# A change to a kernel

A Trainium2 kernel in raw Bass. Each change is traced through the code before it is run; then its result is given, and at the end why.

## The inputs

From the reference program:

~~~python
D_MODEL = 1024
BATCH = 1
SEQ = 256
DEPTH = 2
GRID_W = 64
CTX_LEN = 256
N_MIXERS = 2
HEAD_DIM = 64
NORM_EPS = 1e-6
ATTN_SCALE = HEAD_DIM ** -0.5
A_HEADS = 16
A_KV_HEADS = 4
A_GROUP = A_HEADS // A_KV_HEADS
A_WIDTH = A_HEADS * HEAD_DIM
A_KV_WIDTH = A_KV_HEADS * HEAD_DIM
A_IN = 2 * A_WIDTH + 2 * A_KV_WIDTH
ROPE_THETA = 10000.0
ROPE_AXIS_DIM = HEAD_DIM // 2
ROPE_HALF = ROPE_AXIS_DIM // 2
Q_BLOCK = 128
B_HEADS = 16
B_WIDTH = B_HEADS * HEAD_DIM
B_IN = 4 * B_WIDTH
WIN_R = 8
WIN_C = 16
N_A_LAYERS = (DEPTH + N_MIXERS - 1) // N_MIXERS
N_B_LAYERS = DEPTH // N_MIXERS
N_HEADS = 16
HEAD_DIM_2 = D_MODEL // N_HEADS
MOBA_BLOCK = 256
MOBA_TOPK = 3
N_BUCKETS = 32
MAX_DISTANCE = 128
D_FF = 2816
N_EXPERTS = 8
TOP_K = 2
D_FF_EXPERT = 3584
N_DENSE = (DEPTH + 1) // 2
N_MOE = DEPTH // 2
RMS_EPS = 1e-6
NEG_BIG = -1e30
_drawn_inputs = setup_inputs
def setup_inputs(seed=0):
    out = dict(first_inputs(seed))
    for name, value in second_inputs(seed + 1).items():
        if name != "x":
            out[name + "_2"] = value
    return out
def setup_inputs(seed=0):
    import zlib
    import numpy as np
    out = dict(_drawn_inputs(seed))
    spreads = {}
    factors = {'norm_g': 8.0,
     'a_q_norm_g': 4.456,
     'a_k_norm_g': 8.0,
     'b_rpb': 34.095,
     'final_norm_2': 7.937}
    for name, (base, spread) in spreads.items():
        noise = np.random.default_rng([zlib.crc32(name.encode()), seed]).standard_normal(out[name].shape)
        drawn = base * np.exp(spread * noise) if base else spread * noise
        out[name] = __import__('jax').numpy.asarray(drawn.astype(out[name].dtype))
    for name, factor in factors.items():
        out[name] = (out[name] * factor).astype(out[name].dtype)
    return out
~~~

## The kernel

This version passes the check below. Parts that the changes do not touch are left out, as marked.

~~~python
from contextlib import ExitStack
import numpy as np
import concourse.bass as bass
from concourse import mybir
ALU = mybir.AluOpType
ACT = mybir.ActivationFunctionType
AX = mybir.AxisListType
F32 = mybir.dt.float32
F32R = mybir.dt.float32r
I32 = mybir.dt.int32
U32 = mybir.dt.uint32
P = 128
D = 1024
CH = D // P
TOK = 256
TT = TOK // P
HEADS, HD = 16, 64
PAIRS = HEADS // 2
# ... lines 19 to 25 left out
UW = 2048
NRAW, NSPLIT = 3, 3
# ... lines 28 to 34 left out
QKV_ORDER = [0, 2, 4, 1, 3, 5]
V_NORM, V_BMOD, V_MIX, V_FFN, V_C = 0, 16, 64, 80, 96
NVEC = 112
def shape_constants():
    f = np.float32
    tok = np.arange(TOK)
    inv = f(10000.0) ** (-np.arange(0, 32, 2, dtype=f) / f(32))
    ang = np.stack([(tok // GRID_W).astype(f)[:, None] * inv, (tok % GRID_W).astype(f)[:, None] * inv], 1)
# ... lines 43 to 63 left out
def build(nc, A, out):
    scratch = nc.dram_tensor("t5_rows", [HEADS, T5W], F32, kind="Internal").ap()
# ... lines 66 to 70 left out
    units, at, unit_at = [], {}, {}
    def columns(name, w, blocks=None):
        at.setdefault(name, len(units))
        for cb in blocks or range(w.shape[1] // 512):
            for half in range(2):
                unit_at[name, cb, half] = len(units)
                rows, cols = slice(half * 512, half * 512 + 512), slice(cb * 512, cb * 512 + 512)
                units.append((w[rows, cols].rearrange("(c p) n -> p c n", p=P), 4))
# ... lines 79 to 82 left out
        for cb in range(w.shape[1] // 512):
# ... lines 84 to 90 left out
    def columns_by_half(name, w):
        at[name] = len(units)
        for half in range(2):
            for cb in range(2):
                unit_at[name, cb, half] = len(units)
                rows, cols = slice(half * 512, half * 512 + 512), slice(cb * 512, cb * 512 + 512)
                units.append((w[rows, cols].rearrange("(c p) n -> p c n", p=P), 4))
    columns("qkv0", w_qkv[0], QKV_ORDER)
    columns_by_half("o0", w_o[0])
# ... lines 100 to 114 left out
    columns("qkv1", w_qkv[1], QKV_ORDER)
    columns_by_half("o1", w_o[1])
    NS = len(units)
    blocks_of = {"a_in": [4] * 5, "a_out": [4] * 2, "b_in": [4] * 8, "b_out": [2] * 2, "qkv0": [4, 4, 2, 4, 4, 2],
                 "o0": [2] * 2, "qkv1": [4, 4, 2, 4, 4, 2], "o1": [2] * 2}
    group_engine, group_at = [], {}
    used_by = [None] * NS
    single = 0
    for name in ("mod0", "a_in", "a_out", "b_in", "b_out", "qkv0", "o0", "ff", "qkv1", "o1"):
        group_at[name] = len(group_engine)
        def mod_used(name, cb):
            for half in range(2):
                used_by[unit_at[name, cb, half]] = ("w_used", len([u for u in used_by if u and u[0] == "w_used"]) + 1)
        if name == "mod0":
            for cb in range(4):
                mod_used(name, cb)
            single = 8
            continue
        if name == "ff":
            for j in range(HF):
                for kind, who in ((1, "act"), (3, "dve")):
                    group_engine.append(who)
                    used_by[ff_at[kind, j]] = ("group_product_ready", len(group_engine))
                single += 1
                used_by[ff_at[2, j]] = ("w_used", single)
# ... lines 140 to 146 stand in the diff
            continue
        for pos, n in enumerate(blocks_of[name]):
            cb = QKV_ORDER[pos] if name in ("qkv0", "qkv1") else pos
            single += 1
            group_engine += ["dve" if name[1:] in ("_out", "0", "1") else "act"] * n
            used_by[unit_at[name, cb, 0]] = ("w_used", single)
            used_by[unit_at[name, cb, 1]] = ("group_product_ready", len(group_engine))
            for l, c in mods_after.get((name, cb), []):
                mod_used(f"mod{l}", c)
                single += 2
# ... lines 157 to 178 stand in the diff
    top = ExitStack()
    with top:
        semaphores = {}
        def sem(name):
            if name not in semaphores:
                semaphores[name] = top.enter_context(nc.semaphore(name))
            return semaphores[name]
        def sb(name, shape, dt=F32, ctx=top):
            return ctx.enter_context(nc.sbuf_tensor(name, shape, dt))
        bank = [top.enter_context(nc.psum_tensor(f"bank{i}", [P, 512], F32)) for i in range(8)]
        raw = sb("raw", [P, NRAW, UW])
        w_hi = sb("w_hi", [P, NSPLIT, UW], F32R)
        w_lo = sb("w_lo", [P, NSPLIT, UW], F32R)
# ... lines 192 to 211 left out
        h_hi = sb("h_hi", [P, CH, 2 * TOK], F32R, ahead)
        h_lo = sb("h_lo", [P, CH, 2 * TOK], F32R, ahead)
        prob = sb("prob", [P, 3, 512], F32, ahead)
        prob_t = sb("prob_t", [P, 2, 512], F32, ahead)
# ... lines 216 to 226 left out
        q_a = sb("q_a", [P, PAIRS, 2 * TOK], F32, lay_a)
# ... lines 228 to 237 left out
        q_b = sb("q_b", [P, PAIRS, TOK], F32, lay_b)
        k_b = sb("k_b", [P, PAIRS, 2 * TOK], F32, lay_b)
# ... lines 240 to 243 left out
        with ExitStack() as attended_place:
            att_hi = sb("att_hi", [P, PAIRS, TOK], F32R, attended_place)
            att_lo = sb("att_lo", [P, PAIRS, TOK], F32R, attended_place)
        q_2 = sb("q_2", [P, PAIRS, TOK], F32, lay_2)
        k_2 = sb("k_2", [P, PAIRS, TOK], F32, lay_2)
        v_2 = sb("v_2", [P, TT, D], F32, lay_2)
        bias_t = sb("bias_t", [P, HEADS // 2, T5W], F32, lay_2)
# ... lines 251 to 303 left out
        def x_done_in(name, t=TT - 1):
            return emptied["dve"], emptied_by(group_at[name] + sum(blocks_of[name]) - 1)[1] - (TT - 1 - t)
# ... lines 306 to 308 left out
        def unit_view(ring, n, a):
            return ring[:, n % NRAW, :].rearrange("p (a n) -> p a n", a=a)
# ... lines 311 to 326 left out
        hi_ready, lo_ready, w_used = sem("w_hi_ready"), sem("w_lo_ready"), sem("w_used")
# ... lines 328 to 331 left out
        product = sem("group_product_ready")
        emptied = {"act": sem("bank_emptied_act"), "dve": sem("bank_emptied_dve")}
        def attention_plan():
            plans = {}
            ua = []
            for p in range(PAIRS):
# ... lines 338 to 340 left out
            for p in range(PAIRS):
                for par in range(2):
                    ua.append((2 * p + par, [(t, TOK + t * P, TOK, TOK, t * TOK) for t in range(TT)], PAIRS + p))
            plans["a"] = ua
            plans["b"] = [u for u in ua if u[2] < PAIRS]
            plans["s"] = [(h, [(0, 0, 0, P, 0), (1, P, 0, TOK, P)], h // 2) for h in range(HEADS)]
# ... lines 347 to 349 left out
        LAG = {"a": 2, "b": 2, "s": 3, "m": 2}
        SPLIT_LAG = {"a": 4, "b": 4, "s": 5, "m": 4}
        def attended(part, st, p):
            if st in filled:
                return (att_hi, att_lo)[part][:, p, :]
            ring = (h_hi, h_lo)[part]
            return ring[:, p % PAIRS, p // PAIRS * TOK:(p // PAIRS + 1) * TOK]
# ... lines 357 to 368 left out
        norm_tiles = {"n0": 4, "n1": 4, "f1": 2, "n2": 2, "n3": 2, "n4": 2, "n5": 2, "n6": 2}
        whole = ("n0", "n1", "n2", "n3", "n4")
        signals = {"squares": norm_tiles, "mean": {st: 1 for st in norm_tiles}, "root": {st: 1 for st in norm_tiles},
                   "diag": {st: norm_tiles[st] for st in whole}}
        for role in ("transposed", "h_full", "h_hi", "h_lo"):
# ... lines 374 to 377 left out
        for role in ("scores", "prob", "prob_turned", "prob_t", "mixed"):
            signals[role] = {st: len(plans[st]) for st in "absm"}
        for role in ("gated", "out_hi", "out_lo"):
            signals[role] = {st: plans[st][-1][2] + 1 for st in "absm"}
        stage_sem = {role: sem(role) for role in signals}
        def reached(st, role, n):
            stages = list(signals[role])
            return stage_sem[role], sum(signals[role][s] for s in stages[:stages.index(st)]) + n
# ... lines 386 to 391 stand in the diff
        def t5_bias(h):
            if h < HEADS // 2:
                return [(0, 0, P, bias_t[:, h, 0:P]), (1, P, TOK, bias_t[:, h, P:T5W])]
            c = TT * (h - HEADS // 2)
            return [(0, 0, P, bias_b[:, c, TOK:TOK + P]), (1, P, TOK, bias_b[:, c + 1, TOK:2 * TOK])]
        def softplus_slot(h):
            return softplus[:, h % 4, 0:T5W]
# ... lines 399 to 416 left out
        def _(sp):
            def load_unit(n):
                ap, a = units[n]
                if n >= NRAW + NFIRST:
                    sp.wait_ge(lo_ready, raw_unit_before(n) + 1)
# ... lines 422 to 436 left out
            def load_t5_bias():
                sp.wait_ge(sem("t5_rows_stored"), 16)
                for h in range(HEADS):
# ... lines 440 to 454 left out
            for n in range(NS):
                if n == at["b_out"] + 2:
                    wait_used(sp, unit_at["b_in", 5, 1])
                    load_near_bias(range(BIAS_RING))
                if n == at["b_out"] + 3:
                    load_near_bias(range(BIAS_RING, HEADS))
                if n == at["o0"]:
                    sp.wait_ge(sem("f1_x_done"), 2)
                    load_t5_bias()
                if n == at["o1"] + 3:
# ... lines 465 to 492 left out
        def _(act):
# ... lines 494 to 497 left out
            rows = [(V_C, A["c"].rearrange("l (c p) -> (l c) p", p=P)),
# ... lines 499 to 503 left out
            for r0, src in rows:
# ... lines 505 to 508 left out
            load(work[0:BUCKETS, 3, 0:HEADS], A["rel_bias_2"], "t5_landed")
# ... lines 510 to 514 left out
            def split(upto):
                while state["split"] < min(upto, NS):
# ... lines 517 to 520 left out
                    nc.scalar.activation(w_hi[:, m % NSPLIT, :], raw_unit(m), ACT.Copy).then_inc(hi_ready, 1)
# ... lines 522 to 532 left out
            nc.scalar.activation(prob[0:HEADS, 0, 0:T5W], bank[7][0:HEADS, 0:T5W], ACT.Copy).then_inc(sem("t5_copied"), 1)
            act.wait_ge(sem("t5_copied"), 1)
            act.dma_start(scratch, prob[0:HEADS, 0, 0:T5W]).then_inc(sem("t5_rows_stored"), 16)
            def keep_mod_row(l, cb):
                wait_used(act, unit_at[f"mod{l}", cb, 1])
# ... lines 538 to 550 left out
            def norm(st, tiles, x_done, read_before):
# ... lines 552 to 556 left out
                for c in range(CH):
                    if l is not None and c % 2:
                        act.wait_ge(*reached(st, "transposed", c + 1))
                        act.wait_ge(sem("gain_ready"), l + 1)
                        if c >= 2:
                            act.wait_ge(*reached(st, "h_lo", c - 1))
                        for w in range(tiles // TT):
                            cols = slice(w * TOK, (w + 1) * TOK)
                            last = nc.scalar.activation(work[:, c % 2, cols], bank[4 + c % 4][:, cols], ACT.Identity,
# ... lines 566 to 570 left out
                    nc.scalar.activation(h_hi[:, c, 0:tiles * P], work[:, c % 2, 0:tiles * P], ACT.Copy).then_inc(stage_sem["h_hi"], 1)
            def evacuate(name, pos, i, evac):
                cb = QKV_ORDER[pos] if name in ("qkv0", "qkv1") else pos
                g = group_at[name] + sum(blocks_of[name][:pos]) + i
                act.wait_ge(product, g + 1)
                evac(cb, i, bank[g % 4]).then_inc(emptied["act"], 1)
            def linear(name, blocks, evac, after=None):
                for pos in range(blocks):
                    split(step_unit(name, pos, 1) + 3)
                    for i in range(blocks_of[name][pos]):
                        evacuate(name, pos, i, evac)
                    if after:
                        after(pos)
            def attention(st, evac=None, split_limit=NS):
                plan, lag = plans[st], LAG[st]
# ... lines 586 to 588 left out
                for i in range(n + SPLIT_LAG[st] + 1):
                    if st in filled:
                        for name, pos, half, j in fill(st, i - 1):
                            if half:
                                evacuate(name, pos, j, evac)
                    if i < n:
                        h, segs, _ = plan[i]
# ... lines 596 to 616 left out
                    u = i - lag
                    if 0 <= u < n:
                        w = sum(x[3] for x in plan[u][1])
# ... lines 620 to 623 left out
                          .then_inc(stage_sem["prob_t"], 1)
                    u = i - SPLIT_LAG[st]
                    if u in ends:
                        p = ends[u]
                        act.wait_ge(*reached(st, "gated", p + 1))
                        nc.scalar.activation(attended(0, st, p), gated_slot(p), ACT.Copy).then_inc(stage_sem["out_hi"], 1)
                    if st in filled:
# ... lines 631 to 647 left out
            def mods(name, cb):
                for l, c in mods_after.get((name, cb), []):
                    for half in range(2):
                        split(unit_at[f"mod{l}", c, half] + 3)
                    keep_mod_row(l, c)
            def turn_a(cb):
                mods("a_in", cb)
                if 1 <= cb <= 3:
                    for tt in range(4):
# ... lines 657 to 659 left out
                        cols = slice(tt * P, (tt + 1) * P)
                        if cb - 1 < 2:
                            last = nc.scalar.activation(q_a[:, (cb - 1) * 4:cb * 4, cols], src, ACT.Copy, scale=HD ** -0.5)
                        else:
                            last = nc.scalar.activation(k_a[:, :, cols], src, ACT.Copy)
# ... lines 665 to 667 left out
            linear("a_in", 5, evac_a, turn_a)
            attention("a")
# ... lines 670 to 684 left out
            linear("b_in", 8, evac_b, lambda cb: mods("b_in", cb))
            attention("b")
            split(at["b_out"] + 4)
            split(at["qkv0"] + 2)
# ... lines 689 to 694 left out
            def evac_qkv(flip):
                def evac(cb, i, b):
                    c = cb % 2 * 4 + i
                    if cb < 2:
                        src = flipped(b) if flip else b[:, 0:TOK].rearrange("p (t n) -> p t n", t=TT)
                        return nc.scalar.activation(q_2[:, c, :].rearrange("p (t n) -> p t n", t=TT), src,
                                                    ACT.Copy, scale=HD ** -0.5)
                    if cb < 4:
                        return nc.scalar.activation(k_2[:, c, :], b[:, 0:TOK], ACT.Copy)
# ... lines 704 to 710 stand in the diff
            norm("n3", 2, lambda t: x_done_in("o0", t), last_unit["o0"])
            g0 = group_at["ff"]
            for j in range(HF):
                split(ff_at[1, j] + 3)
                act.wait_ge(product, g0 + 2 * j + 1)
                if j >= 2:
                    act.wait_ge(emptied["dve"], emptied_by(g0 + 2 * j - 3)[1])
                nc.scalar.activation(hid_s[:, j % 2, :], bank[(g0 + 2 * j) % 4][:], ACT.Silu).then_inc(emptied["act"], 1)
                split(ff_at[3, j] + 3)
                act.wait_ge(emptied["dve"], emptied_by(g0 + 2 * j + 1)[1])
                if j >= 2:
                    wait_used(act, ff_at[2, j - 2])
                nc.scalar.activation(hid_hi[:, j % 2, :], hid_f[:, j % 2, :], ACT.Copy).then_inc(sem("ff_hid_hi"), 1)
# ... lines 724 to 731 stand in the diff
                    act.wait_ge(*x_done(t))
                    if t:
                        act.wait_ge(*reached(st, "squares", t))
                    nc.scalar.activation(scratch(t), xs[:, t, :], ACT.Square, accum_out=stat[:, t:t + 1]).then_inc(stage_sem["squares"], 1)
            def round_unit(v, n):
                act.wait_ge(x_landed[n % 6], v * (16 * NV // 6) + 16 * (n // 6 + 1))
                act.wait_ge(x_split_free, v * NV + n + 1)
                nc.scalar.activation(ring6(w_hi, w_hi_x, n, 1)[:, 0, :], ring6(raw, raw_x, n, 1)[:, 0, :], ACT.Copy).then_inc(x_hi_ready, 1)
            squares("n5", TT, lambda t: x_done_in("o1", t), lambda t: prob[:, 0:2, :].rearrange("p a n -> p (a n)"))
# ... lines 741 to 764 left out
            def visit(v, last):
# ... lines 766 to 768 left out
                steps = visit_steps(last)
                for n, kind, j, half in steps:
# ... lines 771 to 800 left out
        def _(dve):
# ... lines 802 to 807 left out
            def split(upto):
                while state["split"] < min(upto, NS):
                    m = state["split"]
                    dve.wait_ge(hi_ready, m + 1)
                    nc.vector.tensor_tensor(w_lo[:, m % NSPLIT, :], raw_unit(m),
                                            w_hi[:, m % NSPLIT, :].bitcast(F32), ALU.subtract).then_inc(lo_ready, 1)
# ... lines 814 to 826 left out
            for w in range(2):
                for t in range(TT):
# ... lines 829 to 834 left out
                    for half in range(2):
                        last = nc.vector.tensor_tensor(o4[:, :, half, :], s4[:, :, half, :], g4[:, :, 1 - half, :], ALU.mult)
# ... lines 837 to 842 left out
            def gains(l):
                dve.wait_ge(sem("mod_ready"), 4 * l + 4)
                for w in range(2):
                    last = nc.vector.scalar_tensor_tensor(gain[:, l, :, w], mod[:, l, CH:2 * CH, w], 1.0,
# ... lines 847 to 859 left out
            def norm(st, tiles, scale, shift, read_before):
# ... lines 861 to 866 left out
                def rest(c):
                    dve.wait_ge(*reached(st, "h_hi", c + 1))
                    if not (shared and c % 2):
                        dve.wait_ge(*reached(st, "h_full", c // 2 + 1 if shared else c + 1))
                    nc.vector.tensor_tensor(h_lo[:, c, 0:width], work[:, c % 2, 0:width],
                                            h_hi[:, c, 0:width].bitcast(F32), ALU.subtract).then_inc(stage_sem["h_lo"], 1)
                for c in range(CH):
# ... lines 874 to 877 left out
                    if c >= 2:
                        dve.wait_ge(*reached(st, "h_lo", c - 1))
                    for w in range(tiles // TT):
                        cols = slice(w * TOK, (w + 1) * TOK)
                        if shift:
                            last = nc.vector.tensor_scalar(work[:, c % 2, cols], bank[4 + c % 4][:, cols], scale(c, w),
                                                           shift(c, w), ALU.mult, ALU.add)
                        else:
                            last = nc.vector.tensor_scalar(work[:, c % 2, cols], bank[4 + c % 4][:, cols], scale(c, w),
# ... lines 887 to 900 left out
            def attention(st, gate, read_before=None, split_limit=NS, raw_free_at=None):
                plan, lag = plans[st], LAG[st]
                ends, n = group_ends(st), len(plan)
                if read_before is not None:
                    wait_used(dve, read_before)
                def finish(i):
                    u = i - lag - 2
                    if u in ends:
                        p = ends[u]
                        dve.wait_ge(*reached(st, "mixed", u + 1))
# ... lines 911 to 917 stand in the diff
                        else:
                            ins = nc.vector.tensor_copy(o, b[:, 0:TOK])
                        ins.then_inc(stage_sem["gated"], 1)
                    u = i - SPLIT_LAG[st] - 1
                    if u in ends:
                        p = ends[u]
                        dst, hi = attended(1, st, p), attended(0, st, p)
                        dve.wait_ge(*reached(st, "out_hi", p + 1))
                        dve.wait_ge(*reached(st, "gated", p + 1))
                        nc.vector.tensor_tensor(dst, work[:, 2 + p % 2, 0:TOK], hi.bitcast(F32), ALU.subtract)\
                          .then_inc(stage_sem["out_lo"], 1)
                for i in range(n + SPLIT_LAG[st] + 2):
                    if st in filled:
                        finish(i)
                    if i < n:
                        h, segs, _ = plan[i]
# ... lines 934 to 974 left out
                    if st not in filled:
                        finish(i)
                    else:
                        before = state["split"]
                        split(min(units_ready(st, i - 1), split_limit))
                        if raw_free_at is not None and before < raw_free_at <= state["split"]:
                            dve.wait_ge(lo_ready, raw_free_at)
                            for k in range(4):
                                dve.nop().then_inc(x_raw_free, 1)
            def residual(name, st, tiles, gates):
                g0 = group_at[name]
                for cb in range(2):
                    split(at[name] + 4 if name in ("o0", "o1") else at[name] + 2 * cb + 4)
                    cols = slice(cb * 512, (cb + 1) * 512)
                    for t in range(tiles):
                        g = g0 + cb * tiles + t
                        dve.wait_ge(product, g + 1)
                        x = xs[:, t, cols]
                        if gates:
                            tmp = work[:, g % 2, :]
                            if g - g0 >= 2:
                                dve.wait_ge(sem(st + "_x_done"), g - g0 - 1)
                            ins = nc.vector.tensor_tensor(tmp, bank[g % 4][:], gate_b[:, gates(t), cols], ALU.mult)
                            ins.then_inc(emptied["dve"], 1)
                            dve.wait_ge(emptied["dve"], emptied_by(g)[1])
                            ins = nc.vector.tensor_tensor(x, x, tmp, ALU.add)
                        else:
                            ins = nc.vector.tensor_tensor(x, x, bank[g % 4][:], ALU.add)
                            ins.then_inc(emptied["dve"], 1)
# ... lines 1004 to 1012 left out
            for cb in range(5):
                split(unit_at["a_in", cb, 1] + 3)
                ahead_to = unit_at["a_in", cb + 1, 1] + 1 if cb < 4 else at["a_out"] + 2
# ... lines 1016 to 1022 left out
                for tt in range(4):
# ... lines 1024 to 1027 left out
                    dve.wait_ge(emptied["act"], group_at["a_in"] + j + 1)
# ... lines 1029 to 1066 left out
            def gate_a(p, b, o):
                w = p // PAIRS
                return nc.vector.tensor_tensor(o, b[:, 0:TOK], z_a[:, p % PAIRS, w * TOK:(w + 1) * TOK], ALU.mult)
            dve.wait_ge(emptied["act"], group_at["a_out"])
            attention("a", gate_a, last_unit["a_in"])
# ... lines 1072 to 1076 left out
            for cb in range(8):
                split(unit_at["b_in", cb, 1] + 3)
# ... lines 1079 to 1081 left out
            dve.wait_ge(emptied["act"], emptied_by(group_at["b_in"] + 31)[1])
            attention("b", gate_bx, last_unit["b_in"])
            add_gates(4, 6)
            dve.wait_ge(sem("gate_ready"), 6)
            residual("b_out", "b", 2, lambda t: 0)
            r = roots("f1", TT)
            dve.wait_ge(sem("final_gain_landed"), 16)
            for t in range(TT):
                nc.vector.scalar_tensor_tensor(xs[:, t, :], xs[:, t, :], r[:, t:t + 1], gate_b[:, 1, :], ALU.mult, ALU.mult)\
# ... lines 1091 to 1097 stand in the diff
            norm("n3", 2, lambda c, w: vec_t[:, V_FFN + c:V_FFN + c + 1], None, last_unit["o0"])
            g0 = group_at["ff"]
            for j in range(HF):
                split(ff_at[1, j] + 3)
                split(ff_at[3, j] + 3)
                dve.wait_ge(product, g0 + 2 * j + 2)
                dve.wait_ge(emptied["act"], emptied_by(g0 + 2 * j)[1])
# ... lines 1105 to 1107 left out
                nc.vector.tensor_tensor(hid_f[:, j % 2, :], hid_s[:, j % 2, :], bank[(g0 + 2 * j + 1) % 4][:], ALU.mult)\
                  .then_inc(emptied["dve"], 1)
                dve.wait_ge(emptied["dve"], emptied_by(g0 + 2 * j + 1)[1])
# ... lines 1111 to 1116 left out
            split(at["qkv1"] + 2)
            for t in range(TT):
                for half in range(2):
                    if (t, half) == (1, 1):
                        wait_used(dve, last_unit["ff"])
                    else:
                        dve.wait_ge(sem("ff_out_ready"), 2 * t + half + 1)
                    x = xs[:, t, half * 512:(half + 1) * 512]
# ... lines 1125 to 1136 stand in the diff
            dve.wait_ge(lo_ready, NS)
            dve.nop().then_inc(x_raw_free, 1)
            residual("o1", "o1", 2, None)
            dve.wait_ge(*x_done_in("o1"))
            for i in range(4):
                dve.nop().then_inc(sem("x_added"), 1)
            chain = [0]
# ... lines 1144 to 1152 left out
            def rest_unit(v, n):
                dve.wait_ge(x_hi_ready, v * NV + n + 1)
                nc.vector.tensor_tensor(ring6(w_lo, w_lo_x, n, 1)[:, 0, :], ring6(raw, raw_x, n, 1)[:, 0, :],
                                        ring6(w_hi, w_hi_x, n, 1)[:, 0, :].bitcast(F32), ALU.subtract).then_inc(x_raw_free, 1)
            def first_rests(n):
                dve.wait_ge(x_hi_ready, n + 1)
                nc.vector.tensor_tensor(ring6(w_lo, w_lo_x, n, 1)[:, 0, :], ring6(raw, raw_x, n, 1)[:, 0, :],
                                        ring6(w_hi, w_hi_x, n, 1)[:, 0, :].bitcast(F32), ALU.subtract).then_inc(first_rest[1], 1)
# ... lines 1161 to 1195 left out
            def gathered(n):
                for b in range(2):
                    dve.wait_ge(sem("xe_hi_ready"), 2 * n + b - 1)
                    cols = slice(4 * b, 4 * b + 4)
                    nc.vector.tensor_tensor(xe_lo[:, cols, :].rearrange("p c s -> p (c s)"), bank[6 + b][:],
                                            xe_hi[:, cols, :].rearrange("p c s -> p (c s)").bitcast(F32), ALU.subtract)\
# ... lines 1202 to 1276 left out
        def _(pool):
# ... lines 1278 to 1296 left out
            for h in range(HEADS):
# ... lines 1298 to 1302 left out
            root("n2", TT)
            root("n3", TT)
            for h in range(HEADS):
                pool.wait_ge(sem(f"bias_landed_{h % BIAS_RING}"), (64 + 32) * (HEADS // BIAS_RING))
# ... lines 1307 to 1309 left out
            root("n4", TT)
# ... lines 1311 to 1316 left out
            for n in (0, 2, 4):
                pool.wait_ge(x_hi_ready, n + 1)
                nc.gpsimd.tensor_tensor(ring6(w_lo, w_lo_x, n, 1)[:, 0, :], ring6(raw, raw_x, n, 1)[:, 0, :],
                                        ring6(w_hi, w_hi_x, n, 1)[:, 0, :].bitcast(F32), ALU.subtract).then_inc(first_rest[0], 1)
            root("n6", TT)
        @block.tensor
        def _(pe):
            def three(out_, a_hi, a_lo, b_hi, b_lo, start, stop):
                nc.tensor.matmul(out_, a_hi, b_hi, start=start, stop=False)
                nc.tensor.matmul(out_, a_hi, b_lo, start=False, stop=False)
                return nc.tensor.matmul(out_, a_lo, b_hi, start=False, stop=stop)
# ... lines 1328 to 1331 left out
            nc.tensor.matmul(bank[7][0:HEADS, 0:T5W], work[0:BUCKETS, 3, 0:HEADS], work[0:BUCKETS, 2, 0:T5W],
                             start=True, stop=True).then_inc(sem("t5_rows"), 1)
            def mod_unit(l, cb, half):
                m = unit_at[f"mod{l}", cb, half]
                pe.wait_ge(lo_ready, m + 1)
# ... lines 1337 to 1344 left out
                hi, lo = unit_view(w_hi, m, 4), unit_view(w_lo, m, 4)
                for c in range(4):
                    k = 4 * half + c
                    nc.tensor.matmul(mod_bank(l, cb)[0:4, :], c_parts[:, k, :], hi[:, c, :], start=(k == 0), stop=False)
                    ins = nc.tensor.matmul(mod_bank(l, cb)[0:4, :], c_parts[:, k, :], lo[:, c, :], start=False, stop=(k == CH - 1))
                ins.then_inc(w_used, 1)
# ... lines 1351 to 1365 left out
            def norm(st, tiles):
                pe.wait_ge(*reached(st, "diag", tiles))
                for c in range(CH):
                    if c >= 4:
                        pe.wait_ge(*reached(st, "h_lo", c - 3))
                    for t in range(tiles):
                        last = nc.tensor.matmul(bank[4 + c % 4][:, t * P:(t + 1) * P], xs[:, t, c * P:(c + 1) * P], diag[:, t, :],
                                                start=True, stop=True)
                    last.then_inc(stage_sem["transposed"], 1)
                pe.wait_ge(*reached(st, "h_lo", CH // 2))
            def half_group(name, pos, half, i, form, first=None):
                m = step_unit(name, pos, half)
                if i == 0:
                    pe.wait_ge(lo_ready, m + 1)
# ... lines 1380 to 1386 stand in the diff
                b = bank[g % 4]
                for c in range(4):
                    k = 4 * half + c
# ... lines 1390 to 1399 stand in the diff
                elif i == blocks_of[name][pos] - 1:
                    ins.then_inc(w_used, 1)
            def linear(name, blocks, forms, after=None, st=None):
                for cb in range(blocks):
                    for half in range(2):
                        for i, f in enumerate(forms(cb)):
                            half_group(name, cb, half, i, f, reached(st, "h_lo", CH) if st and cb == 0 and half else None)
                    if after:
# ... lines 1408 to 1422 stand in the diff
                        ring = len(S_BANK[st])
                        if i >= ring:
                            if st == "s":
                                pe.wait_ge(sem("s_log_weight"), i - ring + 1)
                            else:
                                pe.wait_ge(*reached(st, "exp", i - ring + 1))
# ... lines 1429 to 1435 left out
                    u = i - lag
                    if 0 <= u < n:
# ... lines 1438 to 1441 left out
                        w = sum(x[3] for x in plan[u][1])
                        source = weight_slot(u) if st == "s" else prob[:, u % 3, :]
                        for k in range(w // P):
                            last = nc.tensor.transpose(bank[T_BANK[st][u % turns]][:, k * P:(k + 1) * P], source[:, k * P:(k + 1) * P], eye)
                        last.then_inc(stage_sem["prob_turned"], 1)
                    u = i - lag - 1
                    if 0 <= u < n:
                        h, segs, p = plan[u]
                        par = h % 2 * HD
# ... lines 1451 to 1460 stand in the diff
                                                        prob_t[:, u % 2, c0 + k * P:c0 + (k + 1) * P],
                                                        start=(k == 0), stop=(k == nk // P - 1))
# ... lines 1463 to 1476 stand in the diff
                                     start=True, stop=True).then_inc(sem("gate_spread"), 1)
            rows = lambda n: [("rows", t) for t in range(n)]
            cols = lambda n: [("cols", i, n) for i in range(4)]
            norm("n0", 4)
            def turn_a(cb):
                for l, c in mods_after["a_in", cb]:
# ... lines 1483 to 1499 left out
            linear("a_in", 5, lambda cb: rows(4) if cb < 3 else cols(2 * TOK), turn_a, "n0")
            pe.wait_ge(sem("a_qk_kept"), 12)
            pe.wait_ge(sem("mod_ready"), 8)
            pe.wait_ge(emptied["act"], group_at["a_out"])
            attention("a")
            spread_gates(0, 0)
            spread_gates(1, 2)
            linear("a_out", 2, lambda cb: rows(4))
            pe.wait_ge(sem("gate_ready"), 4)
            norm("n1", 4)
            linear("b_in", 8, lambda cb: cols(TOK) if cb < 2 or cb >= 6 else cols(2 * TOK) if cb < 4 else rows(4),
                   lambda cb: [mod_unit(l, c, half) for l, c in mods_after.get(("b_in", cb), []) for half in range(2)], "n1")
            pe.wait_ge(emptied["act"], emptied_by(group_at["b_in"] + 31)[1])
            pe.wait_ge(sem("mod_row_ready"), 12)
            attention("b")
            spread_gates(0, 4)
# ... lines 1516 to 1524 stand in the diff
                m = ff_at[2, j]
                pe.wait_ge(lo_ready, m + 1)
                pe.wait_ge(sem("ff_hid_lo"), j + 1)
                hi, lo = unit_view(w_hi, m, 2), unit_view(w_lo, m, 2)
                for t in range(TT):
                    for half in range(2):
                        for c in range(2):
                            tok = slice(c * TOK + t * P, c * TOK + (t + 1) * P)
                            n = slice(half * 512, (half + 1) * 512)
                            ins = three(bank[4 + 2 * t + half][:], hid_hi[:, j % 2, tok], hid_lo[:, j % 2, tok], hi[:, c, n], lo[:, c, n],
# ... lines 1535 to 1537 left out
                ins.then_inc(w_used, 1)
            for j in range(HF):
                for kind in (1, 3):
                    m = ff_at[kind, j]
                    g = g0 + 2 * j + (kind == 3)
                    pe.wait_ge(lo_ready, m + 1)
                    who, n = emptied_by(g - 4)
                    pe.wait_ge(emptied[who], n)
                    hi, lo = unit_view(w_hi, m, 8), unit_view(w_lo, m, 8)
                    for i in range(2):
                        for c in range(CH):
                            if g == g0 and c == CH // 2:
                                pe.wait_ge(*reached("n3", "h_lo", CH))
                            f = slice(i * P, (i + 1) * P)
                            ins = three(bank[g % 4][:, i * TOK:(i + 1) * TOK], hi[:, c, f], lo[:, c, f], h_hi[:, c, 0:TOK], h_lo[:, c, 0:TOK],
                                        c == 0, c == CH - 1)
                    ins.then_inc(product, 1)
                if j:
# ... lines 1556 to 1564 stand in the diff
                pe.nop().then_inc(x_split_free, 1)
            pe.wait_ge(sem("route_landed"), 32)
            pe.wait_ge(sem("n5_h_ready"), TT)
            for t in range(TT):
                for half in range(2):
                    for c in range(4):
                        k = 4 * half + c
# ... lines 1572 to 1595 left out
            def expert_unit(v, n, kind, j, half, first=False):
                if first:
# ... lines 1598 to 1600 left out
                hi, lo = ring6(w_hi, w_hi_x, n, 4), ring6(w_lo, w_lo_x, n, 4)
                for c in range(4):
                    if kind == 2:
                        a = slice(c * P, (c + 1) * P)
                        ins = three(bank[4 + half][:], act_hi[:, a], act_lo[:, a], hi[:, c, :], lo[:, c, :],
                                    j == 0 and c == 0, j == NJ - 1 and c == 3)
                    else:
                        ins = three(bank[kind // 2][:], xe_hi[:, 4 * half + c, :], xe_lo[:, 4 * half + c, :], hi[:, c, :], lo[:, c, :],
# ... lines 1609 to 1659 left out
def kernel(**inputs):
# ... lines 1661 to 1665 left out
    A = {k: nc.dram_tensor("in_" + k, a.shape, mybir.dt.from_np(a.dtype), kind="ExternalInput").ap() for k, a in arrays.items()}
# ... lines 1667 to 1670 left out
~~~

## The check

Each version is built for the chip and then run in the instruction-level simulator with its race detector on. The run must end, and the outputs must be finite and agree with the reference within bounds. A version can fail by a data race, a semaphore race, a deadlock, NaN or inf, wrong values, a read of memory that it has not written, or a refusal by the build. The simulator fills memory that was never written with NaN and refuses most reads of bytes that still belong to an earlier tile. The race detector takes semaphore waits and drains, with what follows from them, as order. Queue order serves between TensorE's matmuls and transposes, except in the row-tile case below; on another engine it does not order a compute instruction's write after an earlier compute instruction's read, whatever the distance. It also counts as data races, when nothing orders them, two engines on one PSUM bank and 32-partition quadrant, reads included; two matmuls from different row tiles of one tiling mode into one bank and quadrant; and two Pool instructions in which different Q7 cores both read or both write the same 16 partitions, the cores being counted from each operand's start partition. A wait on an engine's compute instruction covers its earlier compute instructions. Most reads of SBUF or PSUM bytes last written under another tensor's name are refused, padding included.

## Change 1, to the kernel above

~~~diff
--- before.py
+++ after.py
@@ -140,7 +140,7 @@
             continue
         if name in ("o0", "o1"):
             for cb, n in enumerate(blocks_of[name]):
-                single += 1
+                single += cb == 0
                 used_by[unit_at[name, cb, 0]] = ("w_used", single)
                 group_engine += ["dve"] * n
                 used_by[unit_at[name, cb, 1]] = ("group_product_ready", len(group_engine))
@@ -157,22 +157,30 @@
     last_unit = {k: unit_at[k, len(v) - 1, 1] for k, v in blocks_of.items()}
     last_unit["ff"] = ff_at[2, HF - 1]
     filled = {"s": ("qkv0", "o0"), "m": ("qkv1", "o1")}
-    fill_counts = {"s": [3, 3, 2, 2, 2, 2, 2, 2, 1, 1, 0, 0, 0, 0, 1, 1, 1, 1], "m": [3, 3, 2, 2, 2, 2, 2, 2, 1, 1, 0, 0, 0, 1, 1, 1, 1]}
+    project_first = [2, 2, 2, 3, 3, 3, 3, 2]
+    project_second = {"s": [1, 1, 1, 1], "m": [2, 1, 1]}
+    PAIR_LAG = {"s": 8, "m": 7}
+    def pair_step(st, p):
+        return max(HEADS // 2 + len(project_second[st]) + p, 2 * p + PAIR_LAG[st])
     def fill(st, i):
-        name, out = filled[st]
-        steps = [(name, pos, half, j) for pos in (3, 4, 5) for half in range(2) for j in range(blocks_of[name][pos])]
-        steps += [(out, cb, 0, t) for cb in range(2) for t in range(TT)]
-        counts = fill_counts[st]
+        name = filled[st][0]
+        counts = project_first + project_second[st]
+        steps = [(name, pos, half, j) for pos in (2, 3, 4, 5) for half in range(2) for j in range(blocks_of[name][pos])]
         first = sum(counts[:i])
-        return steps[first:first + (counts[i] if 0 <= i < len(counts) else 0)]
+        return steps[first:first + counts[i]] if 0 <= i < len(counts) else []
+    def pairs_at(st, i):
+        return [p for p in range(PAIRS) if pair_step(st, p) == i]
     def step_unit(name, pos, half):
         return unit_at[name, QKV_ORDER[pos] if name in ("qkv0", "qkv1") else pos, half]
     def units_ready(st, i):
-        done = unit_at[filled[st][0], QKV_ORDER[2], 1] + 1
+        name, out = filled[st]
+        done = unit_at[name, QKV_ORDER[1], 1] + 1
         for j in range(i + 1):
-            for name, pos, half, k in fill(st, j):
+            for _, pos, half, k in fill(st, j):
                 if k == blocks_of[name][pos] - 1:
                     done = step_unit(name, pos, half) + 1
+            if PAIRS // 2 - 1 in pairs_at(st, j):
+                done = unit_at[out, 1, 0] + 1
         return done + 3
     def emptied_by(g):
         return group_engine[g], group_engine[:g + 1].count(group_engine[g])
@@ -386,6 +394,8 @@
         S_BANK = {"a": [4, 5, 6, 3], "b": [4, 5, 6, 3], "s": [4, 5], "m": [4, 5]}
         T_BANK = {"a": [7, 0], "b": [7, 0], "s": [7], "m": [7]}
         O_BANK = {"a": [1, 2], "b": [1, 2], "s": [6], "m": [6]}
+        def mixed_slot(st, p):
+            return bank[O_BANK[st][p % len(O_BANK[st])]][:, 0:TOK]
         def near_bias(h):
             c = TT * (h % BIAS_RING)
             return bias_b[:, c:c + TT, TOK:2 * TOK]
@@ -704,7 +714,7 @@
                     return nc.scalar.activation(v_2[:, i, (cb - 4) * 512:(cb - 3) * 512], b[:], ACT.Copy)
                 return evac
             norm("n2", 2, lambda t: (sem("f1_x_done"), 1 + t), last_unit["b_out"])
-            linear("qkv0", 3, evac_qkv(False))
+            linear("qkv0", 2, evac_qkv(False))
             attention("s", evac_qkv(False))
             split(at["o0"] + 4)
             split(at["ff"] + 2)
@@ -724,8 +734,8 @@
                 split(ff_at[1, min(j + 1, HF - 1)] + 2)
             split(at["qkv1"] + 2)
             norm("n4", 2, lambda t: (sem("ff_x_done"), 2 * t + 2), last_unit["ff"])
-            linear("qkv1", 3, evac_qkv(True))
-            attention("m", evac_qkv(True), NS - 1)
+            linear("qkv1", 2, evac_qkv(True))
+            attention("m", evac_qkv(True))
             split(NS)
             def squares(st, tiles, x_done, scratch):
                 for t in range(tiles):
@@ -911,7 +921,7 @@
                         if p >= 2:
                             dve.wait_ge(*reached(st, "out_hi", p - 1))
                             dve.wait_ge(*reached(st, "out_lo", p - 1))
-                        b = bank[O_BANK[st][p % len(O_BANK[st])]]
+                        b = mixed_slot(st, p)
                         o = work[:, 2 + p % 2, 0:TOK]
                         if gate:
                             ins = gate(p, b, o)
@@ -1091,7 +1101,7 @@
                   .then_inc(sem("f1_x_done"), 1)
             dve.wait_ge(sem("f1_x_done"), 2)
             norm("n2", 2, lambda c, w: vec_t[:, V_MIX + c:V_MIX + c + 1], None, last_unit["b_out"])
-            for cb in range(3):
+            for cb in range(2):
                 split(at["qkv0"] + 2 * cb + 4)
             attention("s", None)
             residual("o0", "o0", 2, None)
@@ -1125,12 +1135,12 @@
                     nc.vector.tensor_tensor(x, x, bank[4 + 2 * t + half][:], ALU.add).then_inc(sem("ff_x_done"), 1)
             dve.wait_ge(sem("ff_x_done"), 4)
             norm("n4", 2, lambda c, w: vec_t[:, V_MIX + CH + c:V_MIX + CH + c + 1], None, last_unit["ff"])
-            for cb in range(3):
+            for cb in range(2):
                 split(at["qkv1"] + 2 * cb + 4)
             def unflip_copy(p, b, o):
                 unflip = lambda ap: ap.rearrange("p (t n) -> p t n", t=TT)
                 return nc.vector.tensor_copy(unflip(o), unflip(b[:, 0:TOK])[:, :, ::-1])
-            attention("m", unflip_copy, None, NS - 1, NS - 1)
+            attention("m", unflip_copy, None, NS, NS - 1)
             dve.wait_ge(sem("m_bias_used"), HEADS)
             dve.nop().then_inc(x_raw_free, 1)
             split(NS)
@@ -1380,7 +1390,6 @@
                     if first:
                         pe.wait_ge(*first)
                 hi, lo = unit_view(w_hi, m, 4), unit_view(w_lo, m, 4)
-                x_hi, x_lo = (att_hi, att_lo) if name in ("o0", "o1") else (h_hi, h_lo)
                 g = group_at[name] + sum(blocks_of[name][:pos]) + i
                 if half == 0 and g >= 4:
                     pe.wait_ge(emptied[emptied_by(g - 4)[0]], emptied_by(g - 4)[1])
@@ -1390,10 +1399,10 @@
                     first_, last_ = half == 0 and c == 0, half == 1 and c == 3
                     if form[0] == "rows":
                         cols = slice(form[1] * P, (form[1] + 1) * P)
-                        ins = three(b[:], x_hi[:, k, cols], x_lo[:, k, cols], hi[:, c, :], lo[:, c, :], first_, last_)
+                        ins = three(b[:], h_hi[:, k, cols], h_lo[:, k, cols], hi[:, c, :], lo[:, c, :], first_, last_)
                     else:
                         cols = slice(form[1] * P, (form[1] + 1) * P)
-                        ins = three(b[:, 0:form[2]], hi[:, c, cols], lo[:, c, cols], x_hi[:, k, 0:form[2]], x_lo[:, k, 0:form[2]],
+                        ins = three(b[:, 0:form[2]], hi[:, c, cols], lo[:, c, cols], h_hi[:, k, 0:form[2]], h_lo[:, k, 0:form[2]],
                                     first_, last_)
                 if half:
                     ins.then_inc(product, 1)
@@ -1408,15 +1417,32 @@
                         after(cb)
             def qkv_form(pos, i):
                 return ("rows", i) if pos in (2, 5) else ("cols", i, TOK)
-            def attended_form(t):
-                return ("rows", t)
+            def out_pair(st, p):
+                name = filled[st][1]
+                g0, half = group_at[name], p // 4
+                if p == 0:
+                    pe.wait_ge(emptied["act"], emptied_by(g0 - 1)[1])
+                if p % 4 == 0:
+                    pe.wait_ge(lo_ready, unit_at[name, 1, half] + 1)
+                pe.wait_ge(*reached(st, "out_lo", p + 1))
+                for cb in range(2):
+                    m = unit_at[name, cb, half]
+                    hi, lo = unit_view(w_hi, m, 4), unit_view(w_lo, m, 4)
+                    for t in range(TT):
+                        tok = slice(t * P, (t + 1) * P)
+                        ins = three(bank[(g0 + cb * TT + t) % 4][:], att_hi[:, p, tok], att_lo[:, p, tok], hi[:, p % 4, :], lo[:, p % 4, :],
+                                    p == 0, p == PAIRS - 1)
+                        if p == PAIRS - 1:
+                            ins.then_inc(product, 1)
+                if p == 3:
+                    ins.then_inc(w_used, 1)
             def attention(st):
                 plan, lag = plans[st], LAG[st]
                 starts, n = group_starts(st), len(plan)
                 for i in range(n + lag + 1):
                     if st in filled and i in (0, HEADS // 2):
                         name = filled[st][0]
-                        pe.wait_ge(emptied["act"], emptied_by(group_at[name] + sum(blocks_of[name][:3 if i == 0 else 5]) - 1)[1])
+                        pe.wait_ge(emptied["act"], emptied_by(group_at[name] + sum(blocks_of[name][:2 if i == 0 else 5]) - 1)[1])
                     if i < n:
                         h, segs, _ = plan[i]
                         par = h % 2 * HD
@@ -1451,10 +1477,11 @@
                         homes = len(O_BANK[st])
                         if u in starts and p >= homes:
                             pe.wait_ge(*reached(st, "gated", p - homes + 1))
-                        if st in filled and u == HEADS // 2:
-                            pe.wait_ge(emptied["act"], emptied_by(group_at[filled[st][0]] + 19)[1])
+                        if st in filled and u in (0, HEADS // 2):
+                            name = filled[st][0]
+                            pe.wait_ge(emptied["act"], emptied_by(group_at[name] + sum(blocks_of[name][:3 if u == 0 else 6]) - 1)[1])
                         pe.wait_ge(*reached(st, "prob_t", u + 1))
-                        b = bank[O_BANK[st][p % homes]]
+                        b = mixed_slot(st, p)
                         for t, q0, k0, nk, c0 in segs:
                             for k in range(nk // P):
                                 last = nc.tensor.matmul(b[par:par + HD, t * P:(t + 1) * P], value_operand(st, h, k0 // P + k),
@@ -1463,14 +1490,14 @@
                         last.then_inc(stage_sem["mixed"], 1)
                     if st in filled:
                         for name, pos, half, j in fill(st, i):
-                            if name == filled[st][1] and (pos, j) == (0, 0):
-                                pe.wait_ge(*reached(st, "out_lo", PAIRS // 2))
-                            half_group(name, pos, half, j, qkv_form(pos, j) if name == filled[st][0] else attended_form(j))
+                            half_group(name, pos, half, j, qkv_form(pos, j))
+                        for p in pairs_at(st, i):
+                            out_pair(st, p)
+                if st in filled:
+                    for p in range(PAIRS):
+                        if pair_step(st, p) > n + lag:
+                            out_pair(st, p)
                 pe.wait_ge(*reached(st, "out_lo", max(group_ends(st).values()) + 1))
-            def second_half(name):
-                for cb in range(2):
-                    for t in range(TT):
-                        half_group(name, cb, 1, t, attended_form(t))
             def spread_gates(w, n0):
                 for half in range(2):
                     nc.tensor.matmul(bank[4 + (n0 + half) % 4][:], spread[:, w * P:(w + 1) * P], gate_row[:, half * 512:(half + 1) * 512],
@@ -1516,9 +1543,8 @@
             linear("b_out", 2, lambda cb: rows(2))
             pe.wait_ge(sem("gate_ready"), 6)
             norm("n2", 2)
-            linear("qkv0", 3, lambda pos: cols(TOK) if pos < 2 else rows(2), None, "n2")
+            linear("qkv0", 2, lambda pos: cols(TOK), None, "n2")
             attention("s")
-            second_half("o0")
             norm("n3", 2)
             g0 = group_at["ff"]
             def ff_out(j):
@@ -1556,9 +1582,8 @@
                     ff_out(j - 1)
             ff_out(HF - 1)
             norm("n4", 2)
-            linear("qkv1", 3, lambda pos: cols(TOK) if pos < 2 else rows(2), None, "n4")
+            linear("qkv1", 2, lambda pos: cols(TOK), None, "n4")
             attention("m")
-            second_half("o1")
             pe.wait_ge(product, len(group_engine))
             pe.wait_ge(*x_done_in("o1"))
             for i in range(6):
~~~

### Trace

1. Hunks in order.
- Bookkeeping: `single += cb == 0` gives the two half-0 units of o0/o1 one shared `w_used` value.
- `fill`, `pair_step`, `pairs_at`, `units_ready`: a new schedule. v position 2 moves into attention, and o0/o1 become per-pair steps.
- `mixed_slot`: bank 6 (s, m) or banks 1, 2 (a, b) as a view `[:, 0:TOK]`.
- ACT: `linear` does 2 positions, and the m split limit becomes NS.
- DVE: `b = mixed_slot(st, p)`, two pre-splits, limit NS with `raw_free_at` NS-1.
- PE `half_group`: reads h_hi/h_lo only.
- PE `out_pair`: new reads of att_hi/att_lo, banks 0-3, `product`, `w_used`.
- PE attention: new `emptied` waits; `second_half` goes.

2. Is the fill list consumed exactly? Positions 2, 3, 4, 5 give 4+8+8+4 = 24 steps. `project_first` sums to 20, and both second lists sum to 4. By iteration: i=0 is pos2 half 0; i=1 pos2 half 1; i=2 pos3 half 0 blocks 0,1; i=3 blocks 2,3 and half 1 block 0; i=4 the rest; i=5 to 7 all of pos4. For s, i=8..11 is pos5, one step each; for m, i=8 takes both half-0 blocks, then i=9 and 10. `0 <= i < len(counts)` covers ACT's call with -1. Nothing is lost.

3. Are all pairs projected once? For s, `max(12 + p, 2p + 8)` gives 12,13,14,15,16,18,20,22. The PE loop is i=0..19, and the tail takes steps above 19: pairs 6 and 7. For m the steps are 11,12,13,14,15,17,19,21, the loop ends at 18, and the tail again takes 6 and 7. Each pair runs once, in rising order.

4. PSUM. a_in 20, a_out 8, b_in 32 and b_out 4 put qkv0 at group 64, banks starting at 0. pos2 is groups 72,73 in banks 0,1; pos3 is 74..77 in banks 2,3,0,1. Group 76 opens at i=3 and waits for group 72's emptying; its product came at i=1 and ACT evacuates at its i=2. pos4 opens 78..80 at i=5, needing 74..76 emptied; their products come at i=3,4 and ACT takes the last ones at the start of i=5. Group 83 (i=9) needs 79, product i=6. o0 is 84..87, four distinct banks, opened only after `pe.wait_ge(emptied["act"], emptied_by(g0 - 1)[1])`, which covers every earlier ACT evacuation. Scores, turns and mixing use 4, 5, 7 and 6. So the four long groups, open from p=0 to p=7, share no bank with another group, and no `first_mm` clears them: the Trainium skill on PSUM confines that clearing to the written bank.

5. Is v ready when mixed? For s, mixing head u=0 falls at i=4 and waits for 10 groups emptied, which includes 72 and 73. u=8 falls at i=12 and waits for all 20; group 83 is produced at i=11 and evacuated at ACT i=12. For m the same waits fall at i=3 and i=11, with the last product at i=10. Scores at i=0 need positions 0,1 (`:2`), and i=8 needs positions through 4 (`:5`), whose last products are at i=7. ACT evacuates at the top of its iteration, before it wants that iteration's scores, so the wait closes no printed cycle.

6. Weight slots. Let Q be the first qkv unit: positions occupy Q..Q+11, and o units are (cb0,h0)=Q+12, (cb1,h0)=Q+13, (cb0,h1)=Q+14, (cb1,h1)=Q+15. With three slots, Q+13 needs Q+10 used (pos5 half 0) and Q+15 needs Q+12. Does `w_used` agree? It rises once after pair 3, on the last matmul reading both half-0 units, and both units name that one value. The half-1 units name products g0+2 and g0+4; at p=7 the increments go cb0 t0, cb0 t1, cb1 t0, cb1 t1, so g0+2 arrives after cb0's last read. The counts match.

7. Are units split in time? The start value is Q+4, so up to Q+7: PE's i=2 need (Q+6) is prepared at DVE i=0, and Q+6 needs Q+3, used in `linear`. Q+7, needed at i=3, follows pos2 half 0 and comes at DVE i=1. Q+8, needed at i=5, is split at i=2; Q+10, needed at i=8, at i=5. After pos5 the bound is Q+15, so 12, 13, 14 fill the three slots. Pair 3 raises it to Q+17. For s, pair 4 sits at PE i=16 wanting Q+15; DVE splits it at i=16 from `units_ready(st, 15)`. DVE's i=16 finish needs mixed 11, issued at PE i=15; ACT's out_hi for pair 5 needs DVE's finish at that same i=16, which precedes DVE's split. For m the figures are PE i=15, mixed 11 at PE i=14, scores 15 issued before the block. ACT's own split call lies in lines left out.

8. Is each att slice written first? DVE issues out_lo p at i=2p+7 for s and 2p+6 for m, one iteration before the PE pair step or earlier. `pe.wait_ge(*reached(st, "out_lo", p + 1))` covers att_lo; DVE waited for `out_hi` before reading att_hi, so ACT's write is covered as well. The exit stack suggests that att_hi/att_lo share space with q_2/k_2. Pair p is written only after `gated`, which follows mixed of its second head, and by the Trainium skill on TensorE matmuls complete in program order, so the scores have read that pair. The qkv1 evacuations into q_2 wait for products issued after o0's reads.

9. Arithmetic: pair p holds rows 128p of the contraction; half `p // 4`, chunk `p % 4` addresses them. Start is at p=0 and stop at p=7. `residual` reads bank g%4 with g = g0 + cb*2 + t, the same mapping as `(g0 + cb * TT + t) % 4`. For o1, g0=130 if HF is 11, giving banks 2,3,0,1 on both sides.

10. `mixed_slot` hands gates a 256-column view; `b[:, 0:TOK]` of it is unchanged in gate_a, unflip and the copy. Mixed writes columns t*128 to 256. gate_bx is left out.

11. `raw_free_at` stays NS-1 while the limit rises to NS. For m, pos5's end at j=10 gives Q+15 = NS-1, so at DVE i=11 the test `before < raw_free_at <= state["split"]` holds and four `x_raw_free` increments fire; at i=15 the split goes on to NS without repeating them. The later increments still follow `m_bias_used` and `lo_ready` NS. Open point: SP does something at `n == at["o1"] + 3`, exactly unit NS-1, in lines left out. Earlier that unit was split only after the fifth increment; now pair 4 needs it inside attention. If SP there needs only the four increments, it proceeds; a fifth would close a cycle. The printed code does not settle which.

12. Removed waits: `out_lo` PAIRS//2 is replaced by a wait per pair; `second_half` relied on the closing `out_lo` wait, and the tail pairs have their own. `residual` waits `product` g+1. `norm("n3")` on PE still follows the `out_lo` wait before using banks 4-7.

13. Weighing: counts, banks, slots and att ordering all close. The riskiest new access is `out_pair` reading att_hi/att_lo during attention, closed by the per-pair `out_lo` wait. The remaining doubt is a deadlock through SP's hidden action before the last unit. The forecast is a pass.

Verdict before the run: it passes the check (chance of passing: 77 in 100).

### Result

The version passed the check. It also gave the right result on a Trainium2 chip.

## Why change 1 passed

A near version failed with a data race:

~~~text
PsumBankConflict: PSUM bank conflict (core 0): PE WRITE(bank6) and the earlier DVE READ(bank6) both use PSUM bank 6, partitions 0-31, and nothing orders them: the earlier instruction is DVE instruction #662 and engine PE is only synchronized with DVE instructions through #655.
Prior Instruction I-4962 : DVE TensorCopy wait:S[mixed]>=82 out=[dt.float32@work_set+1024:[[2048, 128], [1, 256]]] in=[dt.float32@bank6_set:[[512, 128], [1, 256]]]  update:S[gated]++1
[cut]
~~~

From that version to this one:

~~~diff
--- before.py
+++ after.py
@@ -394,8 +394,7 @@
         S_BANK = {"a": [4, 5, 6, 3], "b": [4, 5, 6, 3], "s": [4, 5], "m": [4, 5]}
         T_BANK = {"a": [7, 0], "b": [7, 0], "s": [7], "m": [7]}
-        O_BANK = {"a": [1, 2], "b": [1, 2], "s": [6, 6], "m": [6, 6]}
+        O_BANK = {"a": [1, 2], "b": [1, 2], "s": [6], "m": [6]}
         def mixed_slot(st, p):
-            c = p % 2 * TOK if st in filled else 0
-            return bank[O_BANK[st][p % 2]][:, c:c + TOK]
+            return bank[O_BANK[st][p % len(O_BANK[st])]][:, 0:TOK]
         def near_bias(h):
             c = TT * (h % BIAS_RING)
@@ -1476,6 +1475,7 @@
                         h, segs, p = plan[u]
                         par = h % 2 * HD
-                        if u in starts and p >= 2:
-                            pe.wait_ge(*reached(st, "gated", p - 1))
+                        homes = len(O_BANK[st])
+                        if u in starts and p >= homes:
+                            pe.wait_ge(*reached(st, "gated", p - homes + 1))
                         if st in filled and u in (0, HEADS // 2):
                             name = filled[st][0]
~~~

The place most easily broken is bank 6. In stages s and m, every pair is mixed there while DVE copies pairs out of it.

`O_BANK` now lists one home, so `homes` is 1. At each pair's first head from p = 1 on, `if u in starts and p >= homes:` makes PE run `pe.wait_ge(*reached(st, "gated", p - homes + 1))`. Pair 1 thus waits for pair 0's copy. In s, PE issues that mixing at i=6; DVE's `finish` for u = 1 also falls at i=6 and needs only the mixing of i=5, so no cycle closes.

The near version put alternate pairs in the two halves of bank 6, with `c = p % 2 * TOK`, and waited only for `p >= 2`, on pair p-2's copy. Its message shows a DVE TensorCopy reading the first 256 columns of bank6 into `work_set+1024`, the slot of an even pair. The PE write is not named; likely it is the next pair's first mixing matmul, in the other half.

The rule is stated by the message and the check, and by the Trainium skill's PSUM page: a TensorE write and a VectorE read collide per bank and 32-partition quadrant, disjoint columns included. The near version on a chip: not run.

The new out-projection holds by the per-pair `out_lo` wait and by four groups in four separate banks.

The trace in hindsight. The forecast was right. Steps 4, 6, 7 and 8 carried it; recounted, their groups (72 to 87), slots (Q+12 to Q+15), split iterations and `out_lo` iterations hold. There is a gap: steps 4 and 10 put mixing in bank 6 and check the width of `mixed_slot`, but none tests DVE's copy of one pair against PE's mixing of the next, which is where the near version failed. Step 11's open doubt, SP's action before the last unit, rested on left-out lines; the run settles that it does not deadlock. Step 7 left ACT's split call and step 10 `gate_bx` to unseen lines; the run shows no fault there.

To carry over. When a change moves or renames PSUM homes for a result that another engine copies out, check that the writer's wait covers the last copy from the same bank and quadrant; separate columns of one bank do not count as separate homes.
